# A change to a kernel

A Trainium2 kernel in raw Bass. Each change is traced through the code before it is run; then its result is given, and at the end why.

## The inputs

From the reference program:

~~~python
D_MODEL = 1024
BATCH = 1
SEQ = 1024
DEPTH = 2
CHUNK = 64
HEAD_DIM = 64
RMS_EPS = 1e-6
NEG_INF = -1e30
N_HEADS_A = (D_MODEL // 2) // HEAD_DIM
LEFT_CHUNKS_A = 8
REL_CLIP_A = 256
N_HEADS_B = (D_MODEL // 2) // HEAD_DIM
N_KV_B = max(1, N_HEADS_B // 4)
WINDOW_B = 128
BAND_B = WINDOW_B // CHUNK
T5_BUCKETS = 32
T5_MAX_DIST = 128
D_QA = N_HEADS_A * HEAD_DIM
D_QB = N_HEADS_B * HEAD_DIM
D_KVB = N_KV_B * HEAD_DIM
D_IN_AB = 3 * D_QA + D_QB + 2 * D_KVB
D_AB = D_QA + D_QB
SPLITS_AB = (D_QA, 2 * D_QA, 3 * D_QA, 3 * D_QA + D_QB, 3 * D_QA + D_QB + D_KVB)
GMLP_BLOCK = 128
C_GROUPS = 8
C_WIDTH = D_MODEL
D_FF_DENSE = ((8 * D_MODEL // 3 + 255) // 256) * 256
N_EXPERTS = 8
TOP_K = 2
D_FF_EXPERT = 7 * D_MODEL // 2
kernel_name = "hybrid_chunk_stream_encoder"
_drawn_inputs = setup_inputs
def setup_inputs(seed: int = 0) -> dict:
    key = jax.random.key(seed)
    ks = jax.random.split(key, 24)
    f32 = jnp.float32
    d = D_MODEL
    def nrm(k, shape, scale):
        return jax.random.normal(k, shape, f32) * scale
    def gain(k, n):
        return 1.0 + 0.02 * jax.random.normal(k, (n,), f32)
    return {
        "x": nrm(ks[0], (BATCH, SEQ, d), 1.0),
        "norm1_l0": gain(ks[1], d),
        "w_in_l0": nrm(ks[2], (d, D_IN_AB), d ** -0.5),
        "rel_bias_a_l0": nrm(ks[3], (N_HEADS_A, 2 * REL_CLIP_A + 1), 0.1),
        "sinks_b_l0": nrm(ks[4], (N_HEADS_B,), 0.5),
        "w_out_l0": nrm(ks[5], (D_AB, d), D_AB ** -0.5),
        "norm2_l0": gain(ks[6], d),
        "ffn_gate_l0": nrm(ks[7], (d, D_FF_DENSE), d ** -0.5),
        "ffn_up_l0": nrm(ks[8], (d, D_FF_DENSE), d ** -0.5),
        "ffn_down_l0": nrm(ks[9], (D_FF_DENSE, d), D_FF_DENSE ** -0.5),
        "norm1_l1": gain(ks[10], d),
        "w_in_l1": nrm(ks[11], (d, 2 * C_WIDTH), d ** -0.5),
        "v_norm_l1": gain(ks[12], C_WIDTH),
        "w_spatial_l1": nrm(ks[13], (C_GROUPS, GMLP_BLOCK, GMLP_BLOCK), GMLP_BLOCK ** -0.5),
        "b_spatial_l1": 1.0 + 0.1 * jax.random.normal(ks[14], (C_GROUPS, GMLP_BLOCK), f32),
        "w_out_l1": nrm(ks[15], (C_WIDTH, d), C_WIDTH ** -0.5),
        "norm2_l1": gain(ks[16], d),
        "router_l1": nrm(ks[17], (d, N_EXPERTS), d ** -0.5),
        "exp_gate_l1": nrm(ks[18], (N_EXPERTS, d, D_FF_EXPERT), d ** -0.5),
        "exp_up_l1": nrm(ks[19], (N_EXPERTS, d, D_FF_EXPERT), d ** -0.5),
        "exp_down_l1": nrm(ks[20], (N_EXPERTS, D_FF_EXPERT, d), D_FF_EXPERT ** -0.5),
        "t5_bias": nrm(ks[21], (T5_BUCKETS, N_HEADS_B), 0.1),
        "final_norm": gain(ks[22], d),
    }
def setup_inputs(seed=0):
    import zlib
    import numpy as np
    out = dict(_drawn_inputs(seed))
    spreads = {}
    factors = {'norm1_l0': 4.27,
     'rel_bias_a_l0': 2.74,
     'sinks_b_l0': 8.0,
     'v_norm_l1': 49.698,
     'final_norm': 22.537,
     'norm2_l0': 8.0,
     'norm1_l1': 4.22,
     'b_spatial_l1': 3.507,
     'norm2_l1': 16.334,
     't5_bias': 3.315}
    for name, (base, spread) in spreads.items():
        noise = np.random.default_rng([zlib.crc32(name.encode()), seed]).standard_normal(out[name].shape)
        drawn = base * np.exp(spread * noise) if base else spread * noise
        out[name] = __import__('jax').numpy.asarray(drawn.astype(out[name].dtype))
    for name, factor in factors.items():
        out[name] = (out[name] * factor).astype(out[name].dtype)
    return out
~~~

## The kernel

This version passes the check below. Parts that the changes do not touch are left out, as marked.

~~~python
from contextlib import ExitStack
import numpy as np
import concourse.bass as bass
from concourse import mybir
F32 = mybir.dt.float32
F32R = mybir.dt.float32r
U32 = mybir.dt.uint32
I32 = mybir.dt.int32
ALU = mybir.AluOpType
ACT = mybir.ActivationFunctionType
AX = mybir.AxisListType
P = 128
D = 1024
T = 1024
KD = D // P
HALF = T // 2
NT = T // P
CHUNK = 64
HD = 64
NEG = -1e30
EPS = 1e-6
LEFT_A, LEFT_B = 8, 1
TILES_A = (LEFT_A + 2) * CHUNK // P
TILES_B = 2
REL_CLIP = 256
PAIRS_A = PAIRS_B = 4
F_DENSE = 2816
F_EXP = 3584
NE = 8
NG = 8
CAP = 384
WIDTHS = (240, 256, 272, 288, 304, 336, CAP)
PIECES = -(-T // CAP)
NCAND = PIECES * NE
SLOTS = 2 * T + CAP
def t5_onehot():
    width = P + TILES_B * P - 1
    rel = TILES_B * P - 1 - np.arange(width)
    n = np.abs(rel)
    large = 8 + (np.log(np.maximum(n, 1).astype(np.float32) / np.float32(8))
                 / np.float32(np.log(128 / 8)) * np.float32(8)).astype(np.int32)
    large = np.minimum(large, 15)
    bucket = np.where(rel < 0, 16, 0) + np.where(n < 8, n, large)
    return (bucket[None, :] == np.arange(32)[:, None]).astype(np.float32)
EXT_A = P + TILES_A * P - 1
EXT_B = P + TILES_B * P - 1
def build(nc, io):
    ctx = ExitStack()
    with ctx:
        def sem(name):
            return ctx.enter_context(nc.semaphore(name))
        def sb(name, shape, dt=F32, scope=ctx):
            return scope.enter_context(nc.sbuf_tensor(name, shape, dt))
        wraw = sb("wraw", [P, 4, 1024])
        wh = sb("wh", [P, 4, 1024], F32R)
        wl = sb("wl", [P, 4, 1024], F32R)
        ident = sb("ident", [P, P])
        ones = sb("ones", [P, P])
        gains = sb("gains", [P, 4, KD])
        epsc = sb("epsc", [P, 1])
        gate = sb("gate", [P, 2, NT])
        slot = sb("slot", [P, 2, NT], U32)
        itab = sb("itab", [1, 3, NCAND + 1], I32)
        nitem = sb("nitem", [1, 1], I32)
        ps = ctx.enter_context(nc.psum_tensor("ps", [P, 8 * 512], F32))
        def bank(b, n=512, off=0):
            return ps[:, 512 * b + off:512 * b + off + n]
        scope = ExitStack()
        qh, ql, kh, kl = (sb(n, [P, T], F32R, scope) for n in ("qh", "ql", "kh", "kl"))
        vh, vl = (sb(n, [P, NT, P], F32R, scope) for n in ("vh", "vl"))
        scope.close()
        scope = ExitStack()
        hT = sb("hT", [P, KD, T], F32, scope)
        scope.close()
        scope = ExitStack()
        xg = sb("xg", [P, CAP // P, D], F32, scope)
        ybuf = sb("ybuf", [P, 4, CAP], F32, scope)
        yst = sb("yst", [P, CAP // P, 512], F32, scope)
        tokl = sb("tokl", [P, CAP // P], U32, scope)
        scope.close()
        s0 = ExitStack()
        sb("under_q", [P, 2 * T], F32, s0)
        relr = sb("relr", [8, 2 * REL_CLIP + 1], F32, s0)
        col8 = sb("col8", [8, 1], F32, s0)
        extA = sb("extA", [8, EXT_A], F32, s0)
        t5s = sb("t5s", [32, 8], F32, s0)
        onehot = sb("onehot", [32, EXT_B], F32, s0)
        extB = sb("extB", [8, EXT_B], F32, s0)
        never = sb("never", [CHUNK, 8, P], F32, s0)
        s0.close()
        vv = sb("vv", [P, NT, D])
        s1 = ExitStack()
        xh, xl = (sb(n, [P, KD, T], F32R, s1) for n in ("xh", "xl"))
        yT = sb("yT", [P, KD, T], F32, s1)
        s1a = ExitStack()
        sq = sb("sq", [P, 2, HALF], F32, s1a)
        tb = sb("tb", [P, 2, HALF], F32, s1a)
# ... lines 98 to 108 left out
        s1b.close()
        s1.close()
        s2 = ExitStack()
        st = sb("st", [P, 2, HALF], F32, s2)
        xdh, xdl = (sb(n, [P, KD, HALF], F32R, s2) for n in ("xdh", "xdl"))
        ah, al = (sb(n, [P, F_DENSE // P, HALF], F32R, s2) for n in ("ah", "al"))
        s2.close()
        s3 = ExitStack()
        sb("under_xh_xl_yT", [P, 3 * KD * T], F32, s3)
        vgain = sb("vgain", [P, D], F32, s3)
        vgh, vgl = (sb(n, [P, NT, P], F32R, s3) for n in ("vgh", "vgl"))
        ut = sb("ut", [P, T], F32, s3)
        wsh, wsl = (sb(n, [P, NG, P], F32R, s3) for n in ("wsh", "wsl"))
        bsp = sb("bsp", [P, NG, P], F32, s3)
        vstat = sb("vstat", [P, 5, NT], F32, s3)
        s3.close()
        s4 = ExitStack()
        sb("under_norm", [P, 3 * KD * T + 6 * HALF], F32, s4)
        rows = sb("rows", [P, 4, 512], F32, s4)
        rw = sb("rw", [P, KD * NE], F32, s4)
        rwh, rwl = (sb(n, [P, KD * NE], F32R, s4) for n in ("rwh", "rwl"))
        below = sb("below", [P, P], F32, s4)
        tokid = sb("tokid", [P, NT], U32, s4)
        iota8 = sb("iota8", [P, NT, NE], F32, s4)
        lg = sb("lg", [P, NT, NE], F32, s4)
        top8 = sb("top8", [P, NT, 8], F32, s4)
        topi = sb("topi", [P, NT, 8], U32, s4)
        topf = sb("topf", [P, NT, 2], F32, s4)
        pick = sb("pick", [P, 2, NT, NE], F32, s4)
        sent = sb("sent", [P, NT, NE], F32, s4)
        place0 = sb("place0", [P, 3, NE], F32, s4)
        before = sb("before", [P, NT + 1, NE], F32, s4)
        place = sb("place", [P, NT, NE], F32, s4)
        placed = sb("placed", [P, 2, NT, NE], F32, s4)
        slotf = sb("slotf", [P, 2, NT], F32, s4)
        gt = sb("gt", [P, 3, NT], F32, s4)
        zlist = sb("zlist", [P, SLOTS // P], U32, s4)
        cand = sb("cand", [1, 6, NCAND], F32, s4)
        icnt = sb("icnt", [1, NCAND + 1], F32, s4)
        eq = sb("eq", [1, NCAND + 1, NCAND], F32, s4)
        itf = sb("itf", [1, 3, NCAND + 1], F32, s4)
        s4.close()
        pk = sq[0:1].rearrange("p a c -> p (a c)")[:, 0:(NCAND + 1) * NCAND].rearrange("p (i c) -> p i c", c=NCAND)
        s5 = ExitStack()
        mst = sb("mst", [P, 2, CAP], F32, s5)
        exh, exl = (sb(n, [P, KD, CAP], F32R, s5) for n in ("exh", "exl"))
        mah, mal = (sb(n, [P, F_EXP // P, CAP], F32R, s5) for n in ("mah", "mal"))
        s5.close()
        s6 = ExitStack()
        fg = sb("fg", [P, D], F32, s6)
        y1, y2, hr, fo = (sb(n, [P, 2, D], F32, s6) for n in ("y1", "y2", "hr", "fo"))
        fstat = sb("fstat", [P, 3, NT], F32, s6)
        s6.close()
        h_d = nc.dram_tensor("h_d", [P, KD, T], F32)
        xrow_d = nc.dram_tensor("xrow_d", [T, D], F32)
        hrow_d = nc.dram_tensor("hrow_d", [T, D], F32)
        yrow_d = nc.dram_tensor("yrow_d", [SLOTS, D], F32)
        tok_d = nc.dram_tensor("tok_d", [SLOTS, 1], U32)
        extA_d = nc.dram_tensor("extA_d", [8, EXT_A], F32)
        extB_d = nc.dram_tensor("extB_d", [8, EXT_B], F32)
        tabA_d = nc.dram_tensor("tabA_d", [8, P, TILES_A * P], F32)
        tabB_d = nc.dram_tensor("tabB_d", [8, P, TILES_B * P], F32)
        raw = [sem(f"raw{j}") for j in range(4)]
        hi_done, lo_done = sem("hi_done"), sem("lo_done")
        unit_used = sem("unit_used")
        past = sem("past")
        cst = sem("cst"); setup_in = sem("setup_in"); ext_ready = sem("ext_ready")
        ext_st = sem("ext_st"); tab_ld = sem("tab_ld")
        tab_st = sem("tab_st"); t5_mm = sem("t5_mm"); gain_in = sem("gain_in")
        x_in = sem("x_in")
        n_sq, n_squ, n_rs, n_rstd = sem("n_sq"), sem("n_squ"), sem("n_rs"), sem("n_rstd")
        n_t, n_hi, n_lo = sem("n_t"), sem("n_hi"), sem("n_lo")
        bank_full, pj_hi, pj_lo = sem("bank_full"), sem("pj_hi"), sem("pj_lo")
        bias_in, sink_in, sink_cp = sem("bias_in"), sem("sink_in"), sem("sink_cp")
        sc, ttr, ex, es, st2, pn = (sem(n) for n in ("sc", "ttr", "ex", "es", "st2", "pn"))
        tr, pt_hi, pt_lo, pv, y_a, y_d = (sem(n) for n in ("tr", "pt_hi", "pt_lo", "pv", "y_a", "y_d"))
        sp_hi, sp_lo, h_in, op_mm, op_add = (sem(n) for n in ("sp_hi", "sp_lo", "h_in", "op_mm", "op_add"))
        r_in, r_hi, r_lo, lg_mm, lg_cp, r_own, rk_mm = (sem(n) for n in ("r_in", "r_hi", "r_lo", "lg_mm", "lg_cp", "r_own", "rk_mm"))
        g_exp, r_cst, slots_ok, items_ok, tok_z, tok_st = (sem(n) for n in ("g_exp", "r_cst", "slots_ok", "items_ok", "tok_z", "tok_st"))
        tr_mm, row_cp, row_st = sem("tr_mm"), sem("row_cp"), [sem(f"row_st{b}") for b in range(4)]
        list_in, x_got, xt_mm, x_hi, x_lo = (sem(n) for n in ("list_in", "x_got", "xt_mm", "x_hi", "x_lo"))
        y_cp, yt_mm, yst_cp, y_st = (sem(n) for n in ("y_cp", "yt_mm", "yst_cp", "y_st"))
        f_in, f_norm, items_done, f_add, f_sq, f_root, f_own, r_own_p = (sem(n) for n in ("f_in", "f_norm", "items_done", "f_add", "f_sq", "f_root", "f_own", "r_own_p"))
        y_z = sem("y_z")
        f_got, f_out = ([sem(f"{n}{b}") for b in range(2)] for n in ("f_got", "f_out"))
        silu_done, mul_done, act_hi, act_lo, y_add = (sem(n) for n in ("silu_done", "mul_done", "act_hi", "act_lo", "y_add"))
        ws_in, ws_masked, ws_hi, ws_lo, g_in, h_st = (sem(n) for n in ("ws_in", "ws_masked", "ws_hi", "ws_lo", "g_in", "h_st"))
        v_gelu, v_sq, v_stat, v_norm, v_hi, v_lo = (sem(n) for n in ("v_gelu", "v_sq", "v_stat", "v_norm", "v_hi", "v_lo"))
        u_gelu, sv_mm, z_add, v_root = (sem(n) for n in ("u_gelu", "sv_mm", "z_add", "v_root")); tabw = sem("tabw")
        def load_units(sp, src, q, c):
            for j in (2 * c, 2 * c + 1):
                if not (isinstance(q, int) and q == 0):
                    sp.wait_ge(lo_done, 4 * q + j - 3)
                sp.dma_start(wraw[:, j], src[:, j - 2 * c]).then_inc(raw[j], 16)
        def hi_part(act, q, j):
            act.wait_ge(raw[j], 16 * q + 16)
            if not (isinstance(q, int) and q == 0):
                act.wait_ge(unit_used, 4 * q + j - 3)
            act.activation(wh[:, j], wraw[:, j], ACT.Copy).then_inc(hi_done, 1)
        def lo_part(dve, q, j):
            dve.wait_ge(hi_done, 4 * q + j + 1)
            dve.tensor_tensor(wl[:, j], wraw[:, j], wh[:, j].bitcast(F32),
                              ALU.subtract).then_inc(lo_done, 1)
        def product(pe, out, a_hi, a_lo, b_hi, b_lo, first, last):
            pe.matmul(out, a_hi, b_hi, start=first, stop=False)
            pe.matmul(out, a_hi, b_lo, start=False, stop=False)
            return pe.matmul(out, a_lo, b_hi, start=False, stop=last)
        def wtile(w, j, k):
            return w[:, j, k * P:(k + 1) * P]
        def squares_act(act, n, src, half):
            cols = slice(half * HALF, half * HALF + HALF)
            for k in range(KD):
                if 8 * n + k - 1 > 0:
                    act.wait_ge(n_squ, 8 * n + k - 1)
                act.activation(sq[:, k % 2], src[:, k, cols], ACT.Square).then_inc(n_sq, 1)
        def sums(n):
            return bank((7, 5)[n % 2])
        def norm_act(act, n, half, dst, whole=None):
            cols = slice(half * HALF, half * HALF + HALF)
            act.wait_ge(n_squ, 8 * n + 8)
            act.activation(rs[:], sums(n), ACT.Sqrt, bias=epsc[:, 0:1], scale=1.0 / D).then_inc(n_rs, 1)
            for k in range(KD):
                act.wait_ge(n_t, 8 * n + k + 1)
                act.activation(dst(0, k), whole[:, k, cols] if whole else tb[:, k % 2], ACT.Copy).then_inc(n_hi, 1)
        def norm_dve(dve, n, src, half, g, dst, whole=None):
            cols = slice(half * HALF, half * HALF + HALF)
            dve.wait_ge(n_rs, n + 1)
            dve.reciprocal(rstd[:], rs[:]).then_inc(n_rstd, 1)
            dve.wait_ge(n_rstd, n + 1)
            def low(k):
                dve.wait_ge(n_hi, 8 * n + k + 1)
                dve.tensor_tensor(dst(1, k), whole[:, k, cols] if whole else tb[:, k % 2], dst(0, k).bitcast(F32), ALU.subtract).then_inc(n_lo, 1)
            for k in range(KD):
                if 8 * n + k - 1 > 0:
                    dve.wait_ge(n_lo, 8 * n + k - 1)
                dve.scalar_tensor_tensor(whole[:, k, cols] if whole else tb[:, k % 2], src[:, k, cols], gains[:, g, k:k + 1], rstd[:],
                                         ALU.mult, ALU.mult).then_inc(n_t, 1)
                if k >= 1:
                    low(k - 1)
            low(KD - 1)
        def norm_pe(pe, n):
            for k in range(KD):
                pe.wait_ge(n_sq, 8 * n + k + 1)
                pe.matmul(sums(n), ones[:], sq[:, k % 2], start=k == 0, stop=k == KD - 1).then_inc(n_squ, 1)
        def xdst(half):
            return lambda part, k: (xh, xl)[part][:, k, half * HALF:half * HALF + HALF]
# ... lines 255 to 275 left out
        def evac_pairs(hi, lo, b):
            if len(hi.shape) == 3:
                return [(bank(b + g).rearrange("p (a c) -> p a c", c=P), hi[:, 4 * g:4 * g + 4], lo[:, 4 * g:4 * g + 4])
                        for g in range(2)]
            return [(bank(b + g), hi[:, g * HALF:g * HALF + HALF], lo[:, g * HALF:g * HALF + HALF]) for g in range(2)]
        def evac_act(act, m, used, hi, lo, b):
            for g, (src, h_, _) in enumerate(evac_pairs(hi, lo, b)):
                if g == 0:
                    act.wait_ge(bank_full, m + 1)
                else:
                    act.wait_ge(unit_used, used)
                act.activation(h_, src, ACT.Copy).then_inc(pj_hi, 1)
        def evac_dve(dve, e, hi, lo, b):
            for g, (src, h_, l_) in enumerate(evac_pairs(hi, lo, b)):
                dve.wait_ge(pj_hi, e + g + 1)
                dve.tensor_tensor(l_, src, h_.bitcast(F32), ALU.subtract).then_inc(pj_lo, 1)
        Y_OUT = bank(7, 256, 256)
        def tiles_of(t, n):
            return min(t + 1, n)
# ... lines 295 to 313 left out
                def output_read():
                    if t >= 1:
                        pe.wait_ge(y_a, 8 * p + t)
                        pe.wait_ge(y_d, 8 * p + t)
# ... lines 318 to 386 left out
        def attend_act(act, p, n, sink):
            if sink:
                act.activation(sinkp[:], sinks[:, bass.ds(2 * (p - PAIRS_A), 2)], ACT.Copy, scale=-1.0).then_inc(sink_cp, 1)
                act.wait_ge(sink_cp, p - PAIRS_A + 1)
            def exps(t, h):
                w = tiles_of(t, n) * P
                act.wait_ge(ttr, 16 * p + 2 * t + h + 1)
                if sink:
                    act.activation(stat[:, 2, h:h + 1], sinkp[:, h:h + 1], ACT.Exp, bias=stat[:, 0, h:h + 1], scale=-1.0)
                act.activation(prob[:, t % 2, h, 0:w], prob[:, t % 2, h, 0:w], ACT.Exp, bias=stat[:, 0, h:h + 1], scale=-1.0,
                               accum_out=stat[:, 1, h:h + 1]).then_inc(ex, 1)
            exps(0, 0)
            exps(0, 1)
            for t in range(NT):
# ... lines 401 to 403 left out
                for h in range(2):
                    act.wait_ge(tr, 16 * p + 2 * t + h + 1)
                    act.activation(pth[:, h, 0:w], bank(4 + 2 * h, w), ACT.Copy).then_inc(pt_hi, 1)
                if t + 1 < NT:
                    exps(t + 1, 0)
                    exps(t + 1, 1)
                act.wait_ge(pv, 8 * p + t + 1)
                act.activation(yT[0:HD, p, t * P:t * P + P], Y_OUT[0:HD, 0:P], ACT.Copy).then_inc(y_a, 1)
        def split_act(act, n):
            if n == 0:
# ... lines 414 to 418 left out
            for k in range(KD):
                act.activation(xh[:, k], yT[:, k], ACT.Copy).then_inc(sp_hi, 1)
        def split_dve(dve, n):
            for k in range(KD):
                dve.wait_ge(sp_hi, 8 * n + k + 1)
                dve.tensor_tensor(xl[:, k], yT[:, k], xh[:, k].bitcast(F32), ALU.subtract).then_inc(sp_lo, 1)
        def out_proj_pe(pe, q0, n):
            with pe.Fori(0, 2) as i:
                proj_qk_pe(pe, i + q0, 0, 0, lambda half, k: pe.wait_ge(sp_lo, KD * n + k + 1))
                for j in range(1, 4):
                    proj_qk_pe(pe, i + q0, j, 2 * j)
                pe.wait_ge(op_add, 8 * i + (16 * n + 8))
        def out_proj_act(act, q0, n):
            with act.Fori(0, 2) as i:
                for j in range(4):
                    hi_part(act, i + (q0 + 1), j)
# ... lines 435 to 446 left out
        def units(eng, q0, phi, n, body, first=0):
            full, rest = divmod(n, 4)
            if full:
                with eng.Fori(0, full) as i:
                    for r in range(4):
                        body(i + (q0 + (phi + r) // 4), (phi + r) % 4, 4 * i + (first + r))
            for r in range(4 * full, n):
                body(q0 + (phi + r) // 4, (phi + r) % 4, first + r)
# ... lines 455 to 469 left out
        def tiles(eng, q0, phi, nf, body):
            with eng.Fori(0, nf // 2) as i:
                for r in range(4):
                    body(i + (q0 + (phi + r) // 4), (phi + r) % 4, 2 * i + r // 2)
        def gate_up_act(act, q0, phi, nf, n, a_hi, f0, buf):
            def body(q, j, f):
# ... lines 476 to 481 left out
                if up:
                    act.wait_ge(mul_done, f + f0 + 3)
                    o = a_hi[:, bass.ds(f, 1), 0:n].rearrange("p a t -> p (a t)")
                    act.activation(o, buf[:, par, 0:n], ACT.Copy).then_inc(act_hi, 1)
            tiles(act, q0, phi, nf, body)
        def gate_up_dve(dve, q0, phi, nf, n, a_hi, a_lo, f0, buf):
# ... lines 488 to 519 left out
        def feed_act(act, q0, phi, n):
            units(act, q0 + 1, phi, n, lambda q, j, u: hi_part(act, q, j))
        def feed_dve(dve, q0, phi, n):
            units(dve, q0 + 1, phi, n, lambda q, j, u: lo_part(dve, q, j))
        def feed_last_act(act, q0, phi, n):
            hi_part(act, q0 + (1 + (phi + n - 1) // 4), (phi + n - 1) % 4)
        def feed_last_dve(dve, q0, phi, n):
            lo_part(dve, q0 + (1 + (phi + n - 1) // 4), (phi + n - 1) % 4)
        def at(u):
            return divmod(u, 4)
        NF_D = F_DENSE // P
        U_DENSE = 32
        PER_DENSE = 3 * NF_D
        Q_V = (U_DENSE + 2 * PER_DENSE) // 4
        Q_U, Q_OUT1, Q_MOE = Q_V + 2, Q_V + 4, Q_V + 6
        def dense_dst(part, k):
            return (xdh, xdl)[part][:, k]
# ... lines 537 to 601 left out
        def mix_act(act):
# ... lines 603 to 608 left out
            act.wait_ge(n_lo, 48)
            act.activation(wsh[:], yT[:, 0].rearrange("p (g i) -> p g i", g=NG), ACT.Copy).then_inc(ws_hi, 1)
            act.wait_ge(h_st, 16)
            for half in range(2):
# ... lines 613 to 620 left out
            with act.Fori(0, 2) as i:
                for j in range(4):
                    if j >= 1:
                        act.wait_ge(sv_mm, 4 * i + j)
                    act.activation(vgh[:], vv[:, :, bass.ds((4 * i + j) * P, P)], ACT.Copy).then_inc(v_hi, 1)
                    hi_part(act, i + (Q_U + 1), j)
                    if j >= 1:
# ... lines 628 to 681 left out
        R_GATE, R_SENT = 6, 7 + NT
        def route_pe(pe):
            norm_pe(pe, 6)
            norm_pe(pe, 7)
            pe.wait_ge(r_lo, 1)
            for t in range(NT):
                pe.wait_ge(n_lo, 56 if t < NT // 2 else 64)
                c = slice(t * P, t * P + P)
                for k in range(KD):
                    e = slice(k * NE, k * NE + NE)
                    mm = product(pe, bank(6, NE, t * NE), xh[:, k, c], xl[:, k, c], rwh[:, e], rwl[:, e], k == 0, k == KD - 1)
            mm.then_inc(lg_mm, 1)
            for b in range(32):
                if b >= 4:
                    pe.wait_ge(row_cp, b - 3)
                src = (yT, hT)[b // 16]
                for i in range(4):
                    mm = pe.transpose(bank(b % 4, P, P * i), src[:, 4 * (b % 2) + i, b % 16 // 2 * P:b % 16 // 2 * P + P], ident[:])
                mm.then_inc(tr_mm, 1)
                if b == 8:
                    pe.wait_ge(r_own, R_SENT)
                    pe.matmul(bank(5, NT * NE), below[:], sent[:].rearrange("p t e -> p (t e)"), start=True, stop=False)
                    pe.matmul(bank(5, NT * NE), ones[:], before[:, 0:NT].rearrange("p t e -> p (t e)"), start=False, stop=True)
                    pe.matmul(bank(4, NE), ones[:], before[:, NT], start=True, stop=True).then_inc(rk_mm, 1)
        def route_act(act):
            act.wait_ge(op_add, 32)
            squares_act(act, 6, hT, 0)
            squares_act(act, 7, hT, 1)
            norm_act(act, 6, 0, xdst(0), yT)
            norm_act(act, 7, 1, xdst(1), yT)
            act.wait_ge(r_in, 16)
            act.activation(rwh[:], rw[:], ACT.Copy).then_inc(r_hi, 1)
            for b in range(32):
                t = b % 16 // 2
                act.wait_ge(tr_mm, b + 1)
                if b >= 4:
                    act.wait_ge(row_st[b % 4], 16 * (b // 4))
                act.activation(rows[:, b % 4], bank(b % 4), ACT.Copy).then_inc(row_cp, 1)
                if b == 6:
                    act.wait_ge(r_own, R_GATE)
                    act.activation(gt[:, 1], gt[:, 0], ACT.Exp).then_inc(g_exp, 1)
                act.wait_ge(row_cp, b + 1)
                act.dma_start((xrow_d, hrow_d)[b // 16][t * P:t * P + P, 512 * (b % 2):512 * (b % 2) + 512],
                              rows[:, b % 4]).then_inc(row_st[b % 4], 16)
        def route_dve(dve):
            norm_dve(dve, 6, hT, 0, 3, xdst(0), yT)
            norm_dve(dve, 7, hT, 1, 3, xdst(1), yT)
            dve.wait_ge(r_hi, 1)
            dve.tensor_tensor(rwl[:], rw[:], rwh[:].bitcast(F32), ALU.subtract).then_inc(r_lo, 1)
            n = [0]
            def own(ins):
                n[0] += 1
                ins.then_inc(r_own, 1)
                dve.wait_ge(r_own, n[0])
# ... lines 736 to 786 left out
            for r, v in enumerate((3, 4, 0)):
                own(dve.tensor_tensor(pk, eq[:], cand[:, v:v + 1].to_broadcast([1, NCAND + 1, NCAND]), ALU.mult))
                own(dve.tensor_reduce(itf[:, r], pk, AX.X, ALU.add))
            dve.tensor_copy(itab[:], itf[:]).then_inc(items_ok, 1)
        def route_pool(pool):
            pool.wait_ge(op_add, 16)
            pool.wait_ge(y_add, 16)
            pool.wait_ge(z_add, 32)
            pool.memset(below[:], 1.0).then_inc(r_own_p, 1)
            pool.memset(zlist[:], 0).then_inc(r_own_p, 1)
            pool.wait_ge(r_own_p, 2)
            pool.affine_select(out=below[:], in_=below[:], compare_op=ALU.is_gt, fill=0.0, base=0,
                               pattern=[[1, P]], channel_multiplier=-1).then_inc(r_cst, 1)
            pool.iota(iota8[:], [[0, NT], [1, NE]], base=0, channel_multiplier=0,
                      allow_small_or_imprecise_dtypes=True).then_inc(r_cst, 1)
            pool.iota(tokid[:], [[P, NT]], base=0, channel_multiplier=1).then_inc(r_cst, 1)
            pool.iota(icnt[:], [[1, NCAND + 1]], base=1, channel_multiplier=0,
                      allow_small_or_imprecise_dtypes=True).then_inc(r_cst, 1)
            pool.memset(gt[:], 0.0).then_inc(r_cst, 1)
            pool.dma_start(rw[:], io["router"]).then_inc(r_in, 16)
            pool.dma_start(tok_d[:].rearrange("(p n) a -> p (n a)", p=P), zlist[:]).then_inc(tok_z, 16)
            pool.wait_ge(tok_z, 16)
            pool.wait_ge(slots_ok, 1)
            for t in range(NT):
                for c in range(2):
                    pool.indirect_dma_start(tok_d[:], bass.IndirectOffsetOnAxis(ap=slot[:, c, t:t + 1], axis=0),
                                            tokid[:, t:t + 1], None).then_inc(tok_st, 16)
            pool.wait_ge(tok_st, 16 * 2 * NT)
            for b in range(4):
                pool.wait_ge(row_st[b], 16 * 8)
        def fetch_rows(pool, it, base):
            pool.dma_start(tokl[:], tok_d[bass.ds(base, CAP)].rearrange("(s p) a -> p (s a)", p=P),
                           allow_slow_non_contiguous=True).then_inc(list_in, 16)
            pool.wait_ge(list_in, 16 * it + 16)
            pool.sem_inc(past, 1)
            for s_ in range(CAP // P):
                pool.indirect_dma_start(xg[:, s_], None, xrow_d[:],
                                        bass.IndirectOffsetOnAxis(ap=tokl[:, s_:s_ + 1], axis=0)).then_inc(x_got, 16)
        def turn_x_pe(pe, it):
            pe.wait_ge(x_got, 48 * it + 48)
            for k in range(KD):
                if k >= 4:
                    pe.wait_ge(x_lo, 8 * it + (k - 3))
                for s_ in range(CAP // P):
                    mm = pe.transpose(bank(k % 4, P, P * s_), xg[:, s_, k * P:k * P + P], ident[:])
                mm.then_inc(xt_mm, 1)
        def turn_x_act(act, it):
            for k in range(KD):
                act.wait_ge(xt_mm, 8 * it + (k + 1))
                act.activation(exh[:, k], bank(k % 4, CAP), ACT.Copy).then_inc(x_hi, 1)
        def turn_x_dve(dve, it):
            for k in range(KD):
                dve.wait_ge(x_hi, 8 * it + (k + 1))
                dve.tensor_tensor(exl[:, k], bank(k % 4, CAP), exh[:, k].bitcast(F32), ALU.subtract).then_inc(x_lo, 1)
        NF_E = F_EXP // P
        TURNS_E = 3 * NF_E // 4
# ... lines 843 to 845 left out
        def down_e(half):
            u = 2 * NF_E + half * (NF_E // 2)
            return u // 4, u % 4
        def rows_y_pe(pe, it, half):
            pe.wait_ge(y_cp, 8 * it + (4 * half + 4))
            for s_ in range(CAP // P):
                if half == 1:
                    pe.wait_ge(yst_cp, 6 * it + (s_ + 1 + YS0))
                for d in range(4):
                    mm = pe.transpose(bank(4 + s_, P, P * d), ybuf[:, d, s_ * P:s_ * P + P], ident[:])
                mm.then_inc(yt_mm, 1)
        def item_pe(pe, it, n):
# ... lines 858 to 867 left out
            rows_y_pe(pe, it, 1)
        def rows_y_act(act, it, half, n, base):
            for s_ in range(CAP // P):
                if s_ == 0:
                    act.wait_ge(y_st, 64 * it + 32 * half + Y0)
                act.wait_ge(yt_mm, 6 * it + (3 * half + s_ + 1 + YT0))
                act.activation(yst[:, s_], bank(4 + s_), ACT.Copy).then_inc(yst_cp, 1)
            act.wait_ge(yst_cp, 6 * it + (3 * half + 3 + YS0))
            c = slice(512 * half, 512 * half + 512)
# ... lines 877 to 879 left out
            if tail:
                act.dma_start(yrow_d[bass.ds(base + 2 * P, tail), c], yst[0:tail, 2]).then_inc(y_st, 16)
        Y0 = 16
        def copy_y_act(act, it, half, n):
            act.wait_ge(unit_used, 4 * (it * TURNS_E + Q_MOE) + (2 * NF_E + (half + 1) * (NF_E // 2)))
            act.wait_ge(yt_mm, 6 * it + (3 * half + YT0))
            for d_ in range(2, 4):
                act.activation(ybuf[:, d_, 0:n], bank((4, 0)[half] + d_, n), ACT.Copy).then_inc(y_cp, 1)
        def item_act(act, it, n, base):
            q = it * TURNS_E + Q_MOE
            f0 = it * NF_E + F0
# ... lines 891 to 926 left out
        def end_pool(pool):
            pool.wait_ge(items_done, 1)
            pool.dma_start(fg[:], io["final_norm"].partition_broadcast(P)).then_inc(f_in, 16)
            for t in range(NT):
                if t >= 2:
                    pool.wait_ge(f_sq, t - 1)
                b = t % 2
                pool.dma_start(hr[:, b], hrow_d[t * P:t * P + P]).then_inc(f_got[b], 16)
                for c, y in ((0, y1), (1, y2)):
                    pool.indirect_dma_start(y[:, b], None, yrow_d[0:2 * T],
                                            bass.IndirectOffsetOnAxis(ap=slot[:, c, t:t + 1], axis=0)).then_inc(f_got[b], 16)
        def end_dve(dve):
            def finish(t):
                b = t % 2
                dve.wait_ge(f_root, t + 1)
                dve.reciprocal(fstat[:, 2, t:t + 1], fstat[:, 1, t:t + 1]).then_inc(f_own, 1)
                dve.wait_ge(f_own, t + 1)
                dve.scalar_tensor_tensor(fo[:, b], fo[:, b], fstat[:, 2, t:t + 1], fg[:], ALU.mult, ALU.mult).then_inc(f_norm, 1)
# ... lines 945 to 956 left out
        def end_act(act):
            for t in range(NT):
                act.wait_ge(f_add, 2 * t + 2)
                act.activation(hr[:, t % 2], fo[:, t % 2], ACT.Square, accum_out=fstat[:, 0, t:t + 1]).then_inc(f_sq, 1)
                act.wait_ge(f_sq, t + 1)
                act.activation(fstat[:, 1, t:t + 1], fstat[:, 0, t:t + 1], ACT.Sqrt, bias=epsc[:, 0:1],
                               scale=1.0 / D).then_inc(f_root, 1)
        def end_sync(sp):
            for t in range(NT):
                sp.wait_ge(f_norm, t + 1)
                sp.dma_start(io["out"][t * P:t * P + P], fo[:, t % 2]).then_inc(f_out[t % 2], 16)
            for b in range(2):
                sp.wait_ge(f_out[b], 16 * NT // 2)
        QB = 4
        QO = 6
        E_B, M_B = 6 * PAIRS_A, 3 * PAIRS_A
# ... lines 973 to 976 left out
        def _(sp):
            w = io["w_main"]
            def src(u):
                return w[bass.ds(u, 2)].rearrange("u p c -> p u c")
            for c in range(2):
                load_units(sp, src(2 * c), 0, c)
            with sp.Fori(1, U_DENSE // 4) as i:
                for c in range(2):
                    load_units(sp, src(4 * i + 2 * c), i, c)
            for half in range(2):
                n = PER_DENSE // 2
                q0, c0 = divmod((U_DENSE + half * PER_DENSE) // 2, 2)
                with sp.Fori(0, n // 2) as i:
                    for c in range(2):
                        load_units(sp, src(4 * i + (U_DENSE + 2 * c)), i + (q0 + (c0 + c) // 2), (c0 + c) % 2)
                r = n // 2 * 2
                load_units(sp, src(U_DENSE + 2 * r), q0 + (c0 + r) // 2, (c0 + r) % 2)
            with sp.Fori(0, Q_MOE - Q_V) as i:
                for c in range(2):
                    load_units(sp, src(4 * i + (U_DENSE + PER_DENSE + 2 * c)), i + Q_V, c)
            we = io["w_expert"]
            def src_e(e, i, c):
                return we[bass.ds(e * (3 * NF_E) + 4 * i + 2 * c, 2)].rearrange("u p c -> p u c")
            for c in range(2):
                load_units(sp, src_e(0, 0, c), Q_MOE, c)
            sp.wait_ge(items_ok, 1)
            n_items = sp.value_load(nitem[0:1, 0:1], min_val=1, max_val=NCAND)
            with sp.Fori(0, n_items) as it:
                e = sp.value_load(itab[0:1, 0, bass.ds(it, 1)], min_val=0, max_val=NE - 1)
                with sp.Fori(1, TURNS_E) as i:
                    for c in range(2):
                        load_units(sp, src_e(e, i, c), it * TURNS_E + i + Q_MOE, c)
                e1 = sp.value_load(itab[0:1, 0, bass.ds(it + 1, 1)], min_val=0, max_val=NE - 1)
                for c in range(2):
                    load_units(sp, src_e(e1, 0, c), it * TURNS_E + (TURNS_E + Q_MOE), c)
            end_sync(sp)
        @block.gpsimd
        def _(pool):
            pool.memset(ident[:], 0.0).then_inc(cst, 1)
            pool.memset(ones[:], 1.0).then_inc(cst, 1)
            pool.memset(epsc[:], EPS).then_inc(cst, 1)
            pool.wait_ge(cst, 3)
            pool.affine_select(out=ident[:], in_=ident[:], compare_op=ALU.not_equal, fill=1.0, base=0,
                               pattern=[[-1, P]], channel_multiplier=1).then_inc(cst, 1)
            pool.dma_start(gains[:], io["gains"]).then_inc(gain_in, 16)
            pool.dma_start(yT[:], io["xT"].rearrange("(k p) t -> p k t", p=P)).then_inc(x_in, 16)
            pool.dma_start(relr[:], io["rel_rev"]).then_inc(setup_in, 16)
            pool.dma_start(t5s[:], io["t5"]).then_inc(setup_in, 16)
            pool.dma_start(onehot[:], io["onehot"]).then_inc(setup_in, 16)
            pool.wait_ge(ext_ready, 4)
            pool.dma_start(extA_d[:], extA[:]).then_inc(ext_st, 16)
            pool.dma_start(extB_d[:], extB[:]).then_inc(ext_st, 16)
            pool.wait_ge(ext_st, 32)
            for tab, ext, width, n in ((tabA_d, extA_d, EXT_A, TILES_A), (tabB_d, extB_d, EXT_B, TILES_B)):
                pool.dma_start(tab[:], bass.AP(ext, P - 1, [[width, 8], [-1, P], [1, n * P]])).then_inc(tab_ld, 16)
            pool.wait_ge(tab_ld, 32)
            for tab, q0, k0, n in ((tabA_d, 0, TILES_A * P - CHUNK, CHUNK), (tabA_d, CHUNK, 0, CHUNK),
                                   (tabB_d, 0, TILES_B * P - CHUNK, CHUNK), (tabB_d, 0, 0, CHUNK), (tabB_d, CHUNK, 0, P)):
                pool.dma_start(tab[:, q0:q0 + CHUNK, k0:k0 + n].rearrange("h p m -> p h m"), never[:, :, 0:n]).then_inc(tab_st, 16)
            pool.wait_ge(tab_st, 80)
            pool.wait_ge(n_lo, 16)
            pool.dma_start(sinks[:], io["sinks"].rearrange("(a n) -> a n", a=1).partition_broadcast(P)).then_inc(sink_in, 16)
            pool.dma_start(bias[:], tabA_d[0:2].rearrange("h p m -> p h m")).then_inc(bias_in, 16)
            with pool.Fori(1, PAIRS_A) as i:
                pool.wait_ge(ttr, 16 * i)
                pool.sem_inc(past, 1)
                pool.dma_start(bias[:], tabA_d[bass.ds(2 * i, 2)].rearrange("h p m -> p h m")).then_inc(bias_in, 16)
            with pool.Fori(0, PAIRS_B) as i:
                pool.wait_ge(ttr, 16 * i + 16 * PAIRS_A)
                pool.sem_inc(past, 1)
                pool.dma_start(bias[:, :, 0:TILES_B * P],
                               tabB_d[bass.ds(2 * i, 2)].rearrange("h p m -> p h m")).then_inc(bias_in, 16)
            pool.wait_ge(pv, 64)
            pool.dma_start(hT[:], io["xT"].rearrange("(k p) t -> p k t", p=P)).then_inc(h_in, 16)
            pool.wait_ge(y_add, 16)
            pool.dma_start(h_d[:], hT[:]).then_inc(h_st, 16)
            pool.dma_start(yT[:, 0], io["w_spatial"]).then_inc(ws_in, 16)
            pool.wait_ge(n_lo, 48)
            pool.dma_start(vgain[:], io["v_norm"].partition_broadcast(P)).then_inc(g_in, 16)
            pool.dma_start(bsp[:], io["b_spatial"].partition_broadcast(P)).then_inc(g_in, 16)
            pool.wait_ge(z_add, 32)
            pool.dma_start(hT[:], h_d[:]).then_inc(h_in, 16)
            route_pool(pool)
            pool.wait_ge(items_ok, 1)
            n_items = pool.value_load(nitem[0:1, 0:1], min_val=1, max_val=NCAND)
            pool.wait_ge(tr_mm, 32)
            with pool.Fori(0, n_items) as it:
                base = pool.value_load(itab[0:1, 1, bass.ds(it, 1)], min_val=0, max_val=SLOTS - CAP)
                fetch_rows(pool, it, base)
                pool.wait_ge(xt_mm, 8 * it + 8)
                pool.sem_inc(past, 1)
            fetch_rows(pool, n_items, 0)
            pool.wait_ge(xt_mm, 8 * n_items + 8)
            pool.sem_inc(past, 1)
            end_pool(pool)
        @block.tensor
        def _(pe):
            pe.wait_ge(cst, 4)
            pe.wait_ge(setup_in, 48)
            pe.matmul(bank(6)[0:8, 0:EXT_B], t5s[:], onehot[:], start=True, stop=True).then_inc(t5_mm, 1)
            norm_pe(pe, 0)
            norm_pe(pe, 1)
            pe.wait_ge(ext_ready, 4)
            with pe.Fori(0, PAIRS_A) as i:
                proj_qk_pe(pe, i, 0, 0, lambda half, k: pe.wait_ge(n_lo, KD * half + k + 1))
                proj_qk_pe(pe, i, 1, 2)
                proj_v_pe(pe, i, 2, 4, 2)
                attend_pe(pe, i, 6 * i + 6, TILES_A)
            with pe.Fori(0, PAIRS_B // 2) as g:
                proj_qk_pe(pe, g + QB, 0, 0)
                proj_v_pe(pe, g + QB, 1, 4, 1)
                proj_qk_pe(pe, g + QB, 2, 2)
                attend_pe(pe, 2 * g + PAIRS_A, 8 * g + E_B + 6, TILES_B)
                proj_qk_pe(pe, g + QB, 3, 2)
                attend_pe(pe, 2 * g + PAIRS_A + 1, 8 * g + E_B + 8, TILES_B)
            out_proj_pe(pe, QO, 0)
            dense_pe(pe)
            mix_pe(pe)
            route_pe(pe)
            pe.wait_ge(items_ok, 1)
            n_items = pe.value_load(nitem[0:1, 0:1], min_val=1, max_val=NCAND)
            turn_x_pe(pe, 0)
            pe.wait_ge(x_lo, KD)
            with pe.Fori(0, n_items) as it:
                tokens = pe.value_load(itab[0:1, 2, bass.ds(it, 1)], min_val=0, max_val=CAP)
                by_width(pe, tokens, lambda n: item_pe(pe, it, n))
        @block.scalar
        def _(act):
            act.sem_inc(silu_done, 2)
            for j in range(4):
                hi_part(act, 0, j)
            act.wait_ge(x_in, 16)
            act.wait_ge(cst, 4)
            squares_act(act, 0, yT, 0)
            squares_act(act, 1, yT, 1)
            norm_act(act, 0, 0, xdst(0))
            norm_act(act, 1, 1, xdst(1))
            act.wait_ge(sink_in, 16)
            with act.Fori(0, PAIRS_A) as i:
                evac_act(act, 3 * i, 4 * i + 1, qh, ql, 0)
                hi_part(act, i + 1, 0)
                evac_act(act, 3 * i + 1, 4 * i + 2, kh, kl, 2)
                hi_part(act, i + 1, 1)
                evac_act(act, 3 * i + 2, 4 * i + 4, vh, vl, 4)
                hi_part(act, i + 1, 2)
                hi_part(act, i + 1, 3)
                attend_act(act, i, TILES_A, False)
            with act.Fori(0, PAIRS_B // 2) as g:
                evac_act(act, 4 * g + M_B, 4 * g + 4 * QB + 1, kh, kl, 0)
                hi_part(act, g + QB + 1, 0)
                evac_act(act, 4 * g + M_B + 1, 4 * g + 4 * QB + 2, vh, vl, 4)
                hi_part(act, g + QB + 1, 1)
                evac_act(act, 4 * g + M_B + 2, 4 * g + 4 * QB + 3, qh, ql, 2)
                hi_part(act, g + QB + 1, 2)
                attend_act(act, 2 * g + PAIRS_A, TILES_B, True)
                evac_act(act, 4 * g + M_B + 3, 4 * g + 4 * QB + 4, qh, ql, 2)
                hi_part(act, g + QB + 1, 3)
                attend_act(act, 2 * g + PAIRS_A + 1, TILES_B, True)
            split_act(act, 0)
            out_proj_act(act, QO, 0)
            dense_act(act)
            mix_act(act)
            route_act(act)
            act.wait_ge(items_ok, 1)
            n_items = act.value_load(nitem[0:1, 0:1], min_val=1, max_val=NCAND)
            act.sem_inc(y_st, Y0)
            act.sem_inc(yst_cp, YS0)
            act.wait_ge(y_z, 1)
            turn_x_act(act, 0)
            with act.Fori(0, n_items) as it:
                base = act.value_load(itab[0:1, 1, bass.ds(it, 1)], min_val=0, max_val=SLOTS - CAP)
                tokens = act.value_load(itab[0:1, 2, bass.ds(it, 1)], min_val=0, max_val=CAP)
                by_width(act, tokens, lambda n: item_act(act, it, n, base))
            act.wait_ge(y_st, 64 * n_items + Y0)
            act.sem_inc(items_done, 1)
            end_act(act)
        @block.vector
        def _(dve):
            dve.sem_inc(mul_done, 2)
            dve.sem_inc(act_lo, 2)
            dve.wait_ge(setup_in, 48)
            dve.memset(extA[:], 0.0).then_inc(tabw, 1)
            dve.memset(never[:], 8 * NEG).then_inc(ext_ready, 1)
            dve.tensor_scalar(col8[:], relr[:, 0:1], 8.0, None, ALU.mult).then_inc(tabw, 1)
            dve.wait_ge(tabw, 2)
            far = EXT_A - (P + REL_CLIP)
            dve.tensor_scalar(extA[:, 0:far], extA[:, 0:far], col8[:, 0:1], None, ALU.add).then_inc(ext_ready, 1)
            dve.tensor_scalar(extA[:, far:EXT_A], relr[:, 0:EXT_A - far], 8.0, None, ALU.mult).then_inc(ext_ready, 1)
            dve.wait_ge(t5_mm, 1)
            dve.tensor_scalar(extB[:], bank(6)[0:8, 0:EXT_B], 8.0, None, ALU.mult).then_inc(ext_ready, 1)
            for j in range(4):
                lo_part(dve, 0, j)
            dve.wait_ge(gain_in, 16)
            norm_dve(dve, 0, yT, 0, 0, xdst(0))
            norm_dve(dve, 1, yT, 1, 0, xdst(1))
            with dve.Fori(0, PAIRS_A) as i:
                evac_dve(dve, 6 * i, qh, ql, 0)
                lo_part(dve, i + 1, 0)
                evac_dve(dve, 6 * i + 2, kh, kl, 2)
                lo_part(dve, i + 1, 1)
                evac_dve(dve, 6 * i + 4, vh, vl, 4)
                lo_part(dve, i + 1, 2)
                lo_part(dve, i + 1, 3)
                attend_dve(dve, i, TILES_A, False)
            with dve.Fori(0, PAIRS_B // 2) as g:
                evac_dve(dve, 8 * g + E_B, kh, kl, 0)
                lo_part(dve, g + QB + 1, 0)
                evac_dve(dve, 8 * g + E_B + 2, vh, vl, 4)
                lo_part(dve, g + QB + 1, 1)
                evac_dve(dve, 8 * g + E_B + 4, qh, ql, 2)
                lo_part(dve, g + QB + 1, 2)
                attend_dve(dve, 2 * g + PAIRS_A, TILES_B, True)
                evac_dve(dve, 8 * g + E_B + 6, qh, ql, 2)
                lo_part(dve, g + QB + 1, 3)
                attend_dve(dve, 2 * g + PAIRS_A + 1, TILES_B, True)
            split_dve(dve, 0)
            dve.wait_ge(h_in, 16)
            out_proj_dve(dve, QO, 0)
            dense_dve(dve)
            mix_dve(dve)
            route_dve(dve)
            dve.wait_ge(items_ok, 1)
            n_items = dve.value_load(nitem[0:1, 0:1], min_val=1, max_val=NCAND)
            dve.sem_inc(yt_mm, YT0)
            dve.wait_ge(tr_mm, 32)
            dve.memset(ybuf[:], 0.0).then_inc(y_z, 1)
            dve.wait_ge(y_z, 1)
            turn_x_dve(dve, 0)
            with dve.Fori(0, n_items) as it:
                tokens = dve.value_load(itab[0:1, 2, bass.ds(it, 1)], min_val=0, max_val=CAP)
                by_width(dve, tokens, lambda n: item_dve(dve, it, n))
            end_dve(dve)
_SHAPE = (1, T, D)
def _pe_tiles(w):
    k, n = w.shape
    return w.reshape(k // P, P, n // P, P).transpose(2, 1, 0, 3).reshape(n // P, P, k)
def _row_units(w, cols):
    k, n = w.shape
    u = 1024 // cols
    return w.reshape(k // (u * P), u, P, n // cols, cols).transpose(3, 0, 2, 1, 4).reshape(-1, P, 1024)
def _expert_units(a):
    out = np.empty((NE, 3 * F_EXP // P, P, 1024), np.float32)
    for e in range(NE):
        n = 2 * F_EXP // P
        out[e, 0:n:2] = _pe_tiles(a["exp_gate_l1"][e])
        out[e, 1:n:2] = _pe_tiles(a["exp_up_l1"][e])
        out[e, n:] = _row_units(a["exp_down_l1"][e], 512)
    return out.reshape(-1, P, 1024)
# ... lines 1225 to 1253 left out
def kernel(**inputs):
# ... lines 1255 to 1258 left out
    io = {n: nc.dram_tensor("in_" + n, v.shape, mybir.dt.from_np(v.dtype), kind="ExternalInput").ap() for n, v in arrays.items()}
    io["out"] = nc.dram_tensor("out", (T, D), F32, kind="ExternalOutput").ap()
# ... lines 1261 to 1264 left out
~~~

## The check

Each version is built for the chip and then run in the instruction-level simulator with its race detector on. The run must end, and the outputs must be finite and agree with the reference within bounds. A version can fail by a data race, a semaphore race, a deadlock, NaN or inf, wrong values, a read of memory that it has not written, or a refusal by the build. The simulator fills memory that was never written with NaN and refuses most reads of bytes that still belong to an earlier tile.

## Change 1, to the kernel above

~~~diff
--- before.py
+++ after.py
@@ -32,6 +32,7 @@
 WIDTHS = (240, 256, 272, 288, 304, 336, CAP)
 PIECES = -(-T // CAP)
 NCAND = PIECES * NE
+ROWS = 8
 SLOTS = 2 * T + CAP
 def t5_onehot():
     width = P + TILES_B * P - 1
@@ -62,6 +63,7 @@
         slot = sb("slot", [P, 2, NT], U32)
         itab = sb("itab", [1, 3, NCAND + 1], I32)
         nitem = sb("nitem", [1, 1], I32)
+        tokl = sb("tokl", [P, CAP // P], U32)
         ps = ctx.enter_context(nc.psum_tensor("ps", [P, 8 * 512], F32))
         def bank(b, n=512, off=0):
             return ps[:, 512 * b + off:512 * b + off + n]
@@ -76,7 +78,6 @@
         xg = sb("xg", [P, CAP // P, D], F32, scope)
         ybuf = sb("ybuf", [P, 4, CAP], F32, scope)
         yst = sb("yst", [P, CAP // P, 512], F32, scope)
-        tokl = sb("tokl", [P, CAP // P], U32, scope)
         scope.close()
         s0 = ExitStack()
         sb("under_q", [P, 2 * T], F32, s0)
@@ -124,7 +125,6 @@
         s3.close()
         s4 = ExitStack()
         sb("under_norm", [P, 3 * KD * T + 6 * HALF], F32, s4)
-        rows = sb("rows", [P, 4, 512], F32, s4)
         rw = sb("rw", [P, KD * NE], F32, s4)
         rwh, rwl = (sb(n, [P, KD * NE], F32R, s4) for n in ("rwh", "rwl"))
         below = sb("below", [P, P], F32, s4)
@@ -149,6 +149,11 @@
         itf = sb("itf", [1, 3, NCAND + 1], F32, s4)
         s4.close()
         pk = sq[0:1].rearrange("p a c -> p (a c)")[:, 0:(NCAND + 1) * NCAND].rearrange("p (i c) -> p i c", c=NCAND)
+        s4 = ExitStack()
+        sb("under_rows", [P, KD * T + P], F32, s4)
+        rows = sb("rows", [P, ROWS, 512], F32, s4)
+        xg0 = sb("xg0", [P, CAP // P, D], F32, s4)
+        s4.close()
         s5 = ExitStack()
         mst = sb("mst", [P, 2, CAP], F32, s5)
         exh, exl = (sb(n, [P, KD, CAP], F32R, s5) for n in ("exh", "exl"))
@@ -185,7 +190,7 @@
         sp_hi, sp_lo, h_in, op_mm, op_add = (sem(n) for n in ("sp_hi", "sp_lo", "h_in", "op_mm", "op_add"))
         r_in, r_hi, r_lo, lg_mm, lg_cp, r_own, rk_mm = (sem(n) for n in ("r_in", "r_hi", "r_lo", "lg_mm", "lg_cp", "r_own", "rk_mm"))
         g_exp, r_cst, slots_ok, items_ok, tok_z, tok_st = (sem(n) for n in ("g_exp", "r_cst", "slots_ok", "items_ok", "tok_z", "tok_st"))
-        tr_mm, row_cp, row_st = sem("tr_mm"), sem("row_cp"), [sem(f"row_st{b}") for b in range(4)]
+        tr_mm, row_cp, row_st = sem("tr_mm"), sem("row_cp"), [sem(f"row_st{b}") for b in range(ROWS)]
         list_in, x_got, xt_mm, x_hi, x_lo = (sem(n) for n in ("list_in", "x_got", "xt_mm", "x_hi", "x_lo"))
         y_cp, yt_mm, yst_cp, y_st = (sem(n) for n in ("y_cp", "yt_mm", "yst_cp", "y_st"))
         f_in, f_norm, items_done, f_add, f_sq, f_root, f_own, r_own_p = (sem(n) for n in ("f_in", "f_norm", "items_done", "f_add", "f_sq", "f_root", "f_own", "r_own_p"))
@@ -714,15 +719,15 @@
             for b in range(32):
                 t = b % 16 // 2
                 act.wait_ge(tr_mm, b + 1)
-                if b >= 4:
-                    act.wait_ge(row_st[b % 4], 16 * (b // 4))
-                act.activation(rows[:, b % 4], bank(b % 4), ACT.Copy).then_inc(row_cp, 1)
+                if b >= ROWS:
+                    act.wait_ge(row_st[b % ROWS], 16 * (b // ROWS))
+                act.activation(rows[:, b % ROWS], bank(b % 4), ACT.Copy).then_inc(row_cp, 1)
                 if b == 6:
                     act.wait_ge(r_own, R_GATE)
                     act.activation(gt[:, 1], gt[:, 0], ACT.Exp).then_inc(g_exp, 1)
                 act.wait_ge(row_cp, b + 1)
                 act.dma_start((xrow_d, hrow_d)[b // 16][t * P:t * P + P, 512 * (b % 2):512 * (b % 2) + 512],
-                              rows[:, b % 4]).then_inc(row_st[b % 4], 16)
+                              rows[:, b % ROWS]).then_inc(row_st[b % ROWS], 16)
         def route_dve(dve):
             norm_dve(dve, 6, hT, 0, 3, xdst(0), yT)
             norm_dve(dve, 7, hT, 1, 3, xdst(1), yT)
@@ -812,9 +817,9 @@
                     pool.indirect_dma_start(tok_d[:], bass.IndirectOffsetOnAxis(ap=slot[:, c, t:t + 1], axis=0),
                                             tokid[:, t:t + 1], None).then_inc(tok_st, 16)
             pool.wait_ge(tok_st, 16 * 2 * NT)
-            for b in range(4):
-                pool.wait_ge(row_st[b], 16 * 8)
-        def fetch_rows(pool, it, base):
+            for b in range(ROWS):
+                pool.wait_ge(row_st[b], 16 * (16 // ROWS))
+        def fetch_rows(pool, it, base, xg):
             pool.dma_start(tokl[:], tok_d[bass.ds(base, CAP)].rearrange("(s p) a -> p (s a)", p=P),
                            allow_slow_non_contiguous=True).then_inc(list_in, 16)
             pool.wait_ge(list_in, 16 * it + 16)
@@ -822,7 +827,7 @@
             for s_ in range(CAP // P):
                 pool.indirect_dma_start(xg[:, s_], None, xrow_d[:],
                                         bass.IndirectOffsetOnAxis(ap=tokl[:, s_:s_ + 1], axis=0)).then_inc(x_got, 16)
-        def turn_x_pe(pe, it):
+        def turn_x_pe(pe, it, xg=xg):
             pe.wait_ge(x_got, 48 * it + 48)
             for k in range(KD):
                 if k >= 4:
@@ -1057,17 +1062,17 @@
             pool.wait_ge(z_add, 32)
             pool.dma_start(hT[:], h_d[:]).then_inc(h_in, 16)
             route_pool(pool)
+            fetch_rows(pool, 0, 0, xg0)
             pool.wait_ge(items_ok, 1)
             n_items = pool.value_load(nitem[0:1, 0:1], min_val=1, max_val=NCAND)
             pool.wait_ge(tr_mm, 32)
+            for b in range(ROWS):
+                pool.wait_ge(row_st[b], 16 * (32 // ROWS))
             with pool.Fori(0, n_items) as it:
-                base = pool.value_load(itab[0:1, 1, bass.ds(it, 1)], min_val=0, max_val=SLOTS - CAP)
-                fetch_rows(pool, it, base)
+                base = pool.value_load(itab[0:1, 1, bass.ds(it + 1, 1)], min_val=0, max_val=SLOTS - CAP)
                 pool.wait_ge(xt_mm, 8 * it + 8)
                 pool.sem_inc(past, 1)
-            fetch_rows(pool, n_items, 0)
-            pool.wait_ge(xt_mm, 8 * n_items + 8)
-            pool.sem_inc(past, 1)
+                fetch_rows(pool, it + 1, base, xg)
             end_pool(pool)
         @block.tensor
         def _(pe):
@@ -1095,7 +1100,7 @@
             route_pe(pe)
             pe.wait_ge(items_ok, 1)
             n_items = pe.value_load(nitem[0:1, 0:1], min_val=1, max_val=NCAND)
-            turn_x_pe(pe, 0)
+            turn_x_pe(pe, 0, xg0)
             pe.wait_ge(x_lo, KD)
             with pe.Fori(0, n_items) as it:
                 tokens = pe.value_load(itab[0:1, 2, bass.ds(it, 1)], min_val=0, max_val=CAP)
@@ -1143,6 +1148,8 @@
             act.sem_inc(yst_cp, YS0)
             act.wait_ge(y_z, 1)
             turn_x_act(act, 0)
+            for b in range(ROWS):
+                act.wait_ge(row_st[b], 16 * (32 // ROWS))
             with act.Fori(0, n_items) as it:
                 base = act.value_load(itab[0:1, 1, bass.ds(it, 1)], min_val=0, max_val=SLOTS - CAP)
                 tokens = act.value_load(itab[0:1, 2, bass.ds(it, 1)], min_val=0, max_val=CAP)
~~~

### Trace

1. The diff, hunk by hunk.
 - `ROWS = 8` is new.
 - `tokl` moves from the xg/ybuf/yst scope to a permanent slot.
 - `rows` leaves the first s4 scope, so `rw` … `itf` move down 8192 B.
 - A second s4 scope holds `rows` [P,8,512] and `xg0` [P,3,1024], placed `KD * T + P` floats above the base.
 - `row_st` becomes 8 semaphores.
 - `route_act` uses `b % ROWS` for buffer and semaphore; its PSUM source stays `bank(b % 4)`.
 - `route_pool` waits for `16 * (16 // ROWS)` = 32 on each `row_st`, formerly 128 (all stores).
 - `fetch_rows` and `turn_x_pe` take the row buffer as an argument.
 - Pool fetches item 0 into `xg0` before `items_ok`, then waits for tr_mm 32 and row_st 64, and prefetches it+1 inside the loop. The trailing fetch and its xt_mm wait go.
 - PE turns item 0 from `xg0`.
 - Act waits for row_st 64 before its item loop.

2. Placement of `rows` and `xg0`. In floats from the s1 base, xh is 0..8192, xl 8192..16384, yT 16384..24576. `rows` is 8320..12416 and `xg0` 12416..15488, both inside xl. Could they overwrite xl before the logits read it? The logit products precede the b loop on PE. Act writes `rows` only after `act.wait_ge(tr_mm, b + 1)`, and the Trainium skill's TensorE page states that MATMULs complete in program order. DVE's xl writes precede those products through n_lo 64. Pool reaches `xg0` after row_st 32, which follows tr_mm. Closed.

3. Later users of that place. mah starts at 768 + 2·3072 = 6912 and covers 6912..17664, over `rows` and `xg0`. Act waits for all eight row_st at 64 before its item loop, and `turn_x_act(act, 0)` has met xt_mm 8, so the reads of `xg0` are over. The printed writes of a_hi are Act's. Parts of gate_up_dve are left out. Nothing printed breaks this.

4. The moved s4 names now begin at 27648, over ut (27648..28672) and wsh (28672..29696) of s3. `route_pool` waits for z_add 32 before its memsets. The mix lines that use ut are left out, so whether 32 is the last count cannot be confirmed; the printed hT reload relies on the same count. mal ends at 28416 and now covers rw through part of sent; these are route data, and PE, Pool and DVE have finished with them before item 0's products. No failure is shown.

5. Row buffer counts. b=0..7 have no wait; b=8 waits for row_st[0] 16; b=16 waits for 32; b=24 waits for 48; the final value is 64. Could Pool's wait for 32 be met by wrong increments? The third store on a semaphore is issued only after Act itself has seen 32, so 32 means stores b and b+8. b=0..15 write xrow_d, the table that fetch 0 reads. Closed. hrow_d is complete at 64, which Pool awaits before its loop and hence before end_pool.

6. Fetch counts. Fetch 0: list_in 16, x_got 48. Trip it=0: xt_mm 8, then fetch 1 waits for list_in 32 and brings x_got to 96. Trip it=1: xt_mm 16, fetch 2. Last trip: xt_mm 8n, fetch n. `tokl` is rewritten only after xt_mm, which follows x_got, so the old gathers have ended. `xg` overlays hT at 0..3072; tr_mm 32 covers the hT transposes. The index it+1 is at most 24, within NCAND + 1 = 25. Closed.

7. Base 0 for item 0. The table lines are partly left out. SLOTS = 2T + CAP suggests tight packing, with the first nonempty expert at 0. No contradiction is visible.

8. The removed wait. `pool.wait_ge(row_st[b], 16 * 8)` stood ahead of every fetch, so x_got formerly implied that all 32 row stores, and therefore all 32 row copies out of PSUM, were done. Which accesses leaned on that? `route_pe` writes banks 0..3 with b%4, and `turn_x_pe` writes `bank(k % 4, P, P * s_)`, the same banks.

9. The last trips of `route_pe`: b=28 waits for row_cp 25 and fills bank 0; b=29 waits for 26, bank 1; b=30 waits for 27, bank 2; b=31 waits for 28, bank 3. At the end PE knows only that copies b=0..27 are complete. Act still has to read banks 0..3 for b=28..31.

10. Does a later PE wait cover copy b=28? PE next meets `pe.wait_ge(items_ok, 1)`, value_load, then `pe.wait_ge(x_got, 48 * it + 48)` with it=0, so 48. For k=0..3 there is no further wait, because `if k >= 4` guards x_lo. x_got 48 comes from fetch 0, after row_st 32, so it vouches for copies b=0..15 only. The new row_st 64 wait on Pool stands after fetch 0, and Act's stands after `turn_x_act`. Neither reaches PE before k=0.

11. Could items_ok carry it? DVE raises it after the routing table. Its printed link to Act's row loop is g_exp at b=6. Part of route_dve is left out, but the printed `dve.wait_ge(tr_mm, 32)` comes after items_ok and reports transposes, not copies. No printed wait on row_cp reaches 32 except Act's own.

12. The resulting pair: Act's `act.activation(rows[:, b % ROWS], bank(b % 4), ACT.Copy)` at b=28 reads bank 0, while PE's transpose for k=0 writes columns 0..383 of bank 0 on the same partitions. No chain orders them; b=29..31 against k=1..3 are alike. Act can lag, since b=28 waits for row_st[4] to reach 48, that is, for the store of b=20. The Trainium skill's PSUM page says that the hardware does not arbitrate such an access, and that a read and a TensorE write in one bank and quadrant collide.

13. Weighing. Space, counts and new operands hold: `xg0` is a plain SBUF f32 gather target and transpose input. The riskiest access is the early turn of item 0 into banks 0..3, and no printed line closes it. If the race went unseen, rows of h could be replaced, but the unordered pair is met first. The forecast is a data race on PSUM between Act's last row copies and PE's first item transposes. The remaining doubt is the unseen part of route_dve.

Verdict before the run: it fails with a data race (chance of passing: 10 in 100).

### Result

The version failed with a data race.

~~~text
PsumBankConflict: PSUM bank conflict (core 0): PE WRITE(ps) and the earlier Activation READ(ps) both use PSUM bank 0, partitions 0-31, and nothing orders them: the earlier instruction is Activation instruction #961 and engine PE is only synchronized with Activation instructions through #959.
Prior Instruction I-12769 : ACT Activation wait:S[row_st4]>=48 out=[dt.float32@rows_set+2048:[[4096, 128], [1, 512]]] in=[dt.float32@ps_set:[[4096, 128], [1, 512]], 0, 1, 0] func=ActivationFunctionType.Copy  update:S[row_cp]++1
Current Instruction I-5454 :  PE Matmult wait:S[x_got]>=48 out=[dt.float32@ps_set:[[4096, 128], [1, 128]]] in=[dt.float32@ident_set:[[128, 128], [1, 128]], dt.float32@xg0_set:[[3072, 128], [1, 128]]] start_tensor_calc=True stop_tensor_calc=True is_transpose=True tile_size=(128, 128) tile_position=(0, 0) 
~~~

## Trying a fix

Steps 9, 10 and 12 found this. Activation #961 is the `row_cp` copy at b=28, waiting on `row_st4` 48 and reading bank 0; PE's I-5454 is item 0's k=0 transpose, released by `x_got` 48. PE's last `row_cp` wait is 28; it needs 32.

~~~diff
--- before.py
+++ after.py
@@ -1101,4 +1101,5 @@
             pe.wait_ge(items_ok, 1)
             n_items = pe.value_load(nitem[0:1, 0:1], min_val=1, max_val=NCAND)
+            pe.wait_ge(row_cp, 32)
             turn_x_pe(pe, 0, xg0)
             pe.wait_ge(x_lo, KD)
~~~

A `row_cp` count of 32 covers the copies b=28 to b=31, so banks 0 to 3 are free before k=0 to k=3. Act reaches 32 from `tr_mm` and its own stores, neither of which needs item 0, so no deadlock follows. The early fetch stays. The remaining risk is a hidden second fault: base 0 for item 0 and the moved route tables rest partly on left-out lines. Chance of passing: 88 in 100.

The patched version passed the check.

The simulator run confirms the order for all four banks; the patched version was not run on a chip. The wait cures the fault and keeps the early fetch. It orders slightly more than the banks need: k=0 needs only `row_cp` 29, k=1 30 and k=2 31, so counts set bank by bank would also do. For the copies' progress the forecast leaves out `act.wait_ge(r_own, R_GATE)` at b=6, a further wait, though on routing work that precedes item 0.

## Why change 1 failed

The Trainium skill's PSUM page gives the deciding rule: a TensorE write and a ScalarE read in one bank and quadrant at the same time collide, and the hardware does not arbitrate. Before the change, `pool.wait_ge(row_st[b], 16 * 8)` ahead of every fetch protected these banks: all stores done meant all copies out of PSUM done. On a chip, accesses that overlap raise the collision error, with status 1004, and mostly give the read wrong data; a PE write that lands before Act's copy would put wrong data in the row without a collision. How often either happens was not measured.

The trace in hindsight. The forecast was right. Steps 8 to 10 and 12 decided it, and they hold. Steps 3, 4 and 11 leaned on left-out lines, and step 7's base of 0 was a guess. The message settles step 11: no unseen line carried the order to PE. The pass of the patched version bears out, for the simulator and these inputs, the overlays, the base and the early fetch. The trace named no second fault, and none showed.

To carry over. When a prefetch is moved ahead of a wait for stores, list what else that wait implied: here the stores also proved that Act had emptied the PSUM banks which PE refills next, and the last four copies lost their cover.
